# A change to a kernel

A Trainium2 kernel in raw Bass. Each change is traced through the code before it is run; then its result is given, and at the end why.

## The inputs

From the reference program:

~~~python
D_MODEL = 1024
BATCH = 1
SEQ = 512
DEPTH = 1
N_META = 16
BLOCK = 128
MLA_HEADS = 8
QK_NOPE = 64
QK_ROPE = 32
V_HEAD = 64
Q_LORA = 256
KV_LORA = 128
ROPE_THETA = 10000.0
MLA_WIDTH = MLA_HEADS * V_HEAD
CONV_CH = 512
CONV_K = 31
CONV_WIDTH = CONV_CH
MIX_WIDTH = MLA_WIDTH + CONV_WIDTH
IN_COLS = 2 * CONV_CH + Q_LORA + KV_LORA + QK_ROPE
N_KEYS = 128
N_EXPERTS = N_KEYS * N_KEYS
PEER_HEADS = 8
PEER_DK = 128
PEER_DK_HALF = PEER_DK // 2
PEER_TOPK = 16
PEER_CHUNK = 128
NORM_EPS = 1e-6
DEPTH_2 = 2
N_A_LAYERS = DEPTH_2 // 2
N_B_LAYERS = DEPTH_2 - N_A_LAYERS
CONV_WIDTH_2 = 3
FFN_HIDDEN = -(-8 * D_MODEL // (3 * 256)) * 256
N_HEADS = 16
N_KV_GROUPS = 4
HEADS_PER_GROUP = N_HEADS // N_KV_GROUPS
HEAD_DIM = 64
L_CMP = 32
D_CMP = 16
L_SLC = 64
N_SEL = 16
WINDOW = 512
CMP_HIDDEN = 256
Q_BLOCK = 64
N_KV_SETS = 6
RMS_EPS = 1e-5
NEG_INF = -1e30
FORCE_BONUS = 1e4
_drawn_inputs = setup_inputs
def setup_inputs(seed=0):
    out = dict(first_inputs(seed))
    for name, value in second_inputs(seed + 1).items():
        if name != "x":
            out[name + "_2"] = value
    return out
def setup_inputs(seed=0):
    import zlib
    import numpy as np
    out = dict(_drawn_inputs(seed))
    spreads = {}
    factors = {'g_q': 3.397,
     'b_conv_ln': 3.054,
     'g_out_attn': 3.25,
     'g_out_conv': 3.24,
     'g_ffn_norm': 7.147,
     'kv_norm_2': 8.0,
     'cmp_pe_k_2': 22.827,
     'cmp_pe_v_2': 60.604,
     'b_norm_2': 8.0,
     'f_norm_2': 3.506}
    for name, (base, spread) in spreads.items():
        noise = np.random.default_rng([zlib.crc32(name.encode()), seed]).standard_normal(out[name].shape)
        drawn = base * np.exp(spread * noise) if base else spread * noise
        out[name] = __import__('jax').numpy.asarray(drawn.astype(out[name].dtype))
    for name, factor in factors.items():
        out[name] = (out[name] * factor).astype(out[name].dtype)
    return out
~~~

## The kernel

This version passes the check below. Parts that the changes do not touch are left out, as marked.

~~~python
from contextlib import ExitStack
import numpy as np
import concourse.bass as bass
from concourse import mybir
F32 = mybir.dt.float32
F32R = mybir.dt.float32r
F16 = mybir.dt.float16
BF16 = mybir.dt.bfloat16
U32 = mybir.dt.uint32
ALU = mybir.AluOpType
ACT = mybir.ActivationFunctionType
AX = mybir.AxisListType.X
P = 128
D = 1024
DT = D // P
SEQ = 512
NMETA = 16
T1 = SEQ + NMETA
TL = 576
HT = T1 // 2
ST = SEQ // P
HEADS = 8
NOPE = 64
ROPE = 32
VH = 64
# ... lines 26 to 29 left out
CT = CC // P
CK = 31
# ... lines 32 to 40 left out
NG = 4
HPG = NH // NG
HD = 64
LC = 32
DC = 16
NC = (SEQ - LC) // DC + 1
# ... lines 47 to 64 left out
    def __init__(self, nc, ctx, prefix=""):
        self.nc, self.ctx, self.prefix, self.n = nc, ctx, prefix, 0
    def __call__(self, name, shape, dt=F32):
# ... lines 68 to 73 left out
class Count:
    def __init__(self, eng, sem):
        self.eng, self.sem, self.n = eng, sem, 0
    def step(self, ins):
        self.n += 1
        return ins.then_inc(self.sem, 1)
    def wait(self):
        self.eng.wait_ge(self.sem, self.n)
    def link(self, ins):
        self.step(ins)
        self.wait()
class Kit:
    def __init__(self, nc, t, ctx):
        self.nc, self.t, self.ctx = nc, t, ctx
        sb = Lined(nc, ctx)
        if nc.sbuf_base % LINE:
            sb("to_line", [P, (LINE - nc.sbuf_base % LINE) // 4])
        self.hT = sb("hT", [P, DT, T1])
        self.gains = sb("gains", [P, NGAIN])
        self.ones = sb("ones", [P, P])
        self.ident = sb("ident", [P, P])
        self.tri = sb("tri", [P, P])
        self.loaded = [ctx.enter_context(nc.semaphore(f"h_loaded{i}")) for i in range(DT // 2)]
        self.stored = ctx.enter_context(nc.semaphore("output_stored"))
        self.made = ctx.enter_context(nc.semaphore("ones_made"))
        self.feed = Feed(nc, ctx, sb, weights(t))
    def part(self, name):
        return Part(self.feed, name)
    def gain(self, name, j):
        c = GCOL[name] + j
        return self.gains[:, c:c + 1]
# ... lines 105 to 129 left out
class Stage:
    def __init__(self, kit, name):
        self.kit, self.nc, self.name = kit, kit.nc, name
        self.ctx = ExitStack()
        self.sems = []
# ... lines 135 to 142 left out
    def sb(self, name, shape, dt=F32):
        return Lined(self.nc, self.ctx, f"{self.name}_")(name, shape, dt)
    def banks(self, n=8):
        return self.ctx.enter_context(self.nc.psum_tensor(f"{self.name}_psum", [P, n, 512], F32))
    def sem(self, name):
        self.sems.append(self.nc.alloc_semaphore(f"{self.name}_{name}"))
        return self.sems[-1]
class Feed:
    SLOTS = 3
    def __init__(self, nc, ctx, sb, parts):
        self.at = nc.sbuf_base
        self.buf = sb("w", [P, self.SLOTS, D])
        self.hi = sb("w_hi", [P, self.SLOTS, D], F32R)
        self.lo = sb("w_lo", [P, self.SLOTS, D], F32R)
        self.into = [ctx.enter_context(nc.semaphore(f"w_in{i}")) for i in range(self.SLOTS)]
        self.rounded = ctx.enter_context(nc.semaphore("w_rounded"))
        self.split = ctx.enter_context(nc.semaphore("w_split"))
        self.done = ctx.enter_context(nc.semaphore("w_done"))
        self.tiles, self.first, self.count = [], {}, {}
        for name, tiles in parts:
            self.first[name], self.count[name] = len(self.tiles), len(tiles)
            self.tiles += tiles
        self.n_loaded = self.n_rounded = self.n_split = 0
        self.splitter = None
# ... lines 167 to 195 left out
    def __init__(self, feed, name):
        self.feed, self.first, self.count = feed, feed.first[name], feed.count[name]
# ... lines 198 to 213 left out
    return dict(folds=folds, by=by, key=key, rhs=rhs, ks=range(ks) if isinstance(ks, int) else ks, need=need, start=start, stop=stop)
class SplitLinear:
    def __init__(self, st, slots, tiles, part, name="lin"):
        self.slots, self.tiles, self.ring = slots, tiles, part
        assert part.count >= len(tiles)
        self.index, self.place = {}, []
        s = -1
        for n, x in enumerate(tiles):
            s += x["start"]
            self.place.append(s)
            if x["stop"]:
                self.index[x["key"]] = n
        self.done = part.feed.done
        self.free = [st.sem(f"{name}_free{i}") for i in range(len(slots))]
        self.uses = s + 1
    def run(self, pe, only=None):
# ... lines 230 to 274 left out
    def __init__(self, hi, lo):
        self.hi, self.lo = hi, lo
# ... lines 277 to 291 left out
    def __init__(self, parts):
        self.parts = parts
# ... lines 294 to 296 left out
    def __init__(self, st, name, src, dst, n, width, eps, gain, ps, parts, need=None, bufs=None, split=None):
        self.kit = st.kit
        self.src, self.dst, self.n, self.eps, self.gain = src, dst, n, eps, gain
        self.ps, self.parts, self.need, self.dim, self.split = ps, parts, need, n * P, split
        self.width = width
        sq, rs, tmp = bufs or (st.sb(f"{name}_sq", [P, 2, width]), st.sb(f"{name}_rs", [P, width]), None)
        if split is not None and tmp is None:
            tmp = st.sb(f"{name}_tmp", [P, 3, width])
        self.bufs = (sq, rs, tmp)
        self.sq, self.rs = sq[:, :, 0:width], rs[:, 0:width]
        self.tmp = None if tmp is None else tmp[:, :, 0:width]
        self.squared = st.sem(f"{name}_squared")
        self.summed = st.sem(f"{name}_summed")
        self.var = st.sem(f"{name}_var")
        self.root = st.sem(f"{name}_root")
        self.out = st.sem(f"{name}_out")
# ... lines 313 to 317 left out
    def on_act(self, act, meanwhile=None):
        self.squares(act)
        if meanwhile is not None:
            meanwhile()
        self.take_root(act)
# ... lines 323 to 333 left out
    def on_pe(self, pe):
        for j in range(self.n):
            pe.wait_ge(self.squared, j + 1)
            for i, x in enumerate(self.cols(self.sq[:, j % 2, :])):
                mm = pe.matmul(self.ps[:, i, 0:x.shape[-1]], self.kit.ones[:, :], x,
                               start=(j == 0), stop=(j == self.n - 1))
            mm.then_inc(self.summed, 1)
    def on_dve(self, dve, own):
        self.variance(dve)
        self.finish(dve, own)
# ... lines 344 to 359 left out
        to, at = split
# ... lines 361 to 372 left out
    def __init__(self, st, name, total, *args, **kw):
        super().__init__(st, name, *args, **kw)
        self.total = total
        self.added = st.sem(f"{name}_added")
# ... lines 377 to 387 left out
    def on_pe(self, pe):
        pe.wait_ge(self.added, self.n - 1)
        pe.matmul(self.ps[:, 0, 0:self.width], self.kit.ones[:, :], self.total[:, :], start=True, stop=True)\
          .then_inc(self.summed, self.n)
class Late:
    def __init__(self, st, name, src, n, eps, gain, ps, need=None, square_gain=None, like=None, bufs=None):
        self.kit, self.src, self.n, self.eps, self.gain = st.kit, src, n, eps, gain
        self.ps, self.need, self.square_gain = ps, need, square_gain
# ... lines 396 to 403 left out
        self.summed = st.sem(f"{name}_summed")
# ... lines 405 to 409 left out
        self.after = like
    def on_act(self, act, j0, j1):
        for j in range(j0, j1):
            if self.need is not None:
                act.wait_ge(self.need[0], self.need[1](j))
            if j >= 2:
                act.wait_ge(self.added, max(j - 1, 2))
            elif self.after is not None:
                act.wait_ge(self.after.added, self.n - 1 + j)
            if self.square_gain is None:
                act.activation(self.sq[:, j % 2, :], self.src(j), ACT.Square).then_inc(self.squared, 1)
            else:
                act.activation(self.sq[:, j % 2, :], self.src(j), ACT.Square, scale=self.square_gain(j)).then_inc(self.squared, 1)
# ... lines 423 to 433 left out
    def on_pe(self, pe):
        pe.wait_ge(self.added, self.n)
        pe.matmul(self.ps, self.kit.ones[:, :], self.total[:, :], start=True, stop=True).then_inc(self.summed, 1)
    def high_on_act(self, act, to, j0=0, j1=None):
# ... lines 438 to 441 left out
    def low_on_dve(self, dve, to, j0=0, j1=None):
# ... lines 443 to 459 left out
class Conv:
    def __init__(self, kit, src, acc):
        self.kit, self.src, self.acc = kit, src, acc
        self.taps = [0] * CT
        self.last = [0] * CT
    def new_stage(self):
        self.last = [0] * CT
    def run(self, dve, own, m, there=CT):
        for _ in range(m):
# ... lines 469 to 477 left out
            if k:
                ins = dve.scalar_tensor_tensor(out=acc, in0=src, scalar=w, in1=acc, op0=ALU.mult, op1=ALU.add)
# ... lines 480 to 490 left out
def front(kit, out):
    nc, t = kit.nc, kit.t
    with Stage(kit, "front") as st:
        ps = st.banks()
        hn = out["hn"]
        conv_in, conv = out["conv_in"], out["conv"]
# ... lines 497 to 524 left out
        tiles = []
# ... lines 526 to 540 left out
        with nc.Block() as block:
# ... lines 542 to 590 left out
            def _(act):
# ... lines 592 to 595 left out
                for key in order:
# ... lines 597 to 611 left out
                    elif kind == "q" and c < 2:
                        for e in range(4):
                            act.activation(out["qT"][0:NOPE, 4 * c + e, :],
                                           slot[e % 2 * NOPE:(e % 2 + 1) * NOPE, e // 2, :], ACT.Copy,
                                           scale=-DQ ** -0.5).then_inc(act_steps, 1)
# ... lines 617 to 645 left out
            def _(dve):
# ... lines 647 to 663 left out
                for key in order:
                    kind, c = key
# ... lines 666 to 713 left out
                    elif kind == "q" and c >= 2:
# ... lines 715 to 722 left out
                        for a in range(4):
                            own.step(dve.tensor_tensor(out["qT"][NOPE:DQ, 4 * (c - 2) + a, :],
                                                       rot[a * ROPE:(a + 1) * ROPE, 0, 0:SEQ],
                                                       rot[a * ROPE:(a + 1) * ROPE, 1, 0:SEQ], ALU.add))
                        own.wait()
# ... lines 728 to 881 stand in the diff
        rows_squared, rows_added = st.sem("rows_squared"), st.sem("rows_added")
        conv_done, ln_sum, centred, silu_done = (st.sem(n) for n in ("conv_done", "ln_sum", "centred", "silu_done"))
        total, squared4 = st.sb("total", [P, SEQ]), st.sb("squared4", [P, CT, SEQ])
        ln = SumNorm(st, "ln", total, lambda j: acc[:, j, :], lambda j: acc[:, j, :], CT, SEQ, EPS1,
                  lambda j: 1.0, ps[:, 6:7, :], 1, need=(centred, lambda j: j + 1),
                  bufs=(squared4, st.sb("ln_rs", [P, SEQ]), None))
        cn = SumNorm(st, "cn", total, lambda j: acc[:, j, :], lambda j: acc[:, j, :], CT, SEQ, EPS1,
# ... lines 889 to 896 stand in the diff
        assert conv.taps[on_tensor] == 0
        first = conv_steps + 1
        with nc.Block() as block:
            @block.tensor
            def _(pe):
                def mean():
                    pe.wait_ge(conv_done, CT - 1)
                    pe.matmul(ps[:, 6, :], kit.ones[:, :], total[:, :], start=True, stop=True).then_inc(ln_sum, 1)
                def sum_cn():
                    pe.wait_ge(ln.var, 1)
                    cn.on_pe(pe)
                def sum_ln():
                    pe.wait_ge(centred, 1)
# ... lines 910 to 916 stand in the diff
                    for k in range(2 * n, min(2 * (n + 1), CK)):
                        tap(k)
# ... lines 919 to 929 stand in the diff
                pool.wait_ge(rows_added, 1)
                pool.tensor_tensor(io["attn_sum"][:, :], io["attn_sum"][:, :], squares[:, 2, :], ALU.add).then_inc(rows_added, 1)
                pool.wait_ge(rows_added, 2)
            @block.scalar
            def _(act):
                def square(row):
                    act.wait_ge(at.s["flushed"], row + 1)
                    act.activation(squares[:, row, :], attn[:, row, :], ACT.Square).then_inc(rows_squared, 1)
                def silu():
                    for c in range(CT):
                        act.wait_ge(ln.out, c + 1)
                        act.activation(acc[:, c, :], acc[:, c, :], ACT.Silu, bias=kit.gain("b_conv_ln", c),
                                       scale=kit.gain("g_conv_ln", c)).then_inc(silu_done, 1)
                    cn.squares(act)
# ... lines 944 to 950 stand in the diff
                own, taps = Count(dve, own_sem), Count(dve, conv_sem)
                conv.new_stage()
                def centre():
                    dve.wait_ge(ln_sum, 1)
                    own.link(dve.tensor_scalar(mu[:, :], ps[:, 6, :], 1.0 / CC, None, ALU.mult))
                    for c in range(CT):
                        dve.tensor_tensor(acc[:, c, :], acc[:, c, :], mu[:, :], ALU.subtract).then_inc(centred, 1)
                    dve.wait_ge(centred, CT)
                def factor():
                    dve.wait_ge(cn.root, 1)
                    own.link(dve.reciprocal(cn.rs, cn.rs))
                steps = {first + 1: centre, first + 3: lambda: ln.sum_on_dve(dve), first + 5: lambda: ln.variance(dve),
# ... lines 963 to 965 left out
                def between(n):
                    if n < conv_steps:
                        conv.run(dve, taps, per_step)
                    if n == conv_steps:
                        taps.wait()
                        dve.wait_ge(diag_used, CK)
# ... lines 972 to 982 left out
HB = 8
QB = 16
QUAD = 8
DUP = 4
# ... lines 987 to 993 left out
def peer(kit, io):
# ... lines 995 to 997 left out
    with Stage(kit, "peer") as st:
        ps = st.banks()
# ... lines 1000 to 1002 left out
        def at(name, off, shape, dt=F32):
            return nc.alloc_sbuf_tensor_at(f"peer_{name}", shape, dt, offset=base + off)
        keys = at("keys", 0, [P, PH, NK])
        qT = at("qT", 4096, [P, PH, SEQ])
# ... lines 1007 to 1023 left out
        raw = Split(at("raw_hi", 20480, [P, DT, SEQ], F32R), at("raw_lo", 36864, [P, DT, SEQ], F32R))
# ... lines 1025 to 1059 left out
        groups[0]["row"] = nc.alloc_sbuf_tensor_at("peer_row_here0", [P, D], F32, offset=io["mixT_at"] + 12288)
        for g, x in enumerate(groups[1:]):
            x["row"] = st.sb(f"row_here{g + 1}", [P, D])
# ... lines 1063 to 1071 left out
        scored = st.sem("scored")
# ... lines 1073 to 1075 left out
        exped = st.sem("exped")
        ready = st.sem("gates_ready")
        turned = st.sem("turned")
# ... lines 1079 to 1101 left out
        summed = st.sem("gathered_sum_done")
# ... lines 1103 to 1107 left out
        PAIRS = (0, 2, 6)
# ... lines 1109 to 1120 left out
        tiles = [tile(("o", n), by=output(n)) for n in range(DT)]
# ... lines 1122 to 1148 left out
        with nc.Block() as block:
# ... lines 1150 to 1232 left out
                def score(r, half):
                    j = ROUTE[r]
                    pe.wait_ge(s_copied, 4 * r + 2 * half)
                    if r == scored_first:
                        pe.wait_ge(rows_copied, 1)
                    for h in range(PH):
                        lo = half * (P // 2)
                        mm = pe.matmul(ps[:, 4 + h // 4, (h % 4) * NK:(h % 4 + 1) * NK],
                                       qT[lo:lo + P // 2, h, j * P:(j + 1) * P], keys[lo:lo + P // 2, h, :],
                                       start=True, stop=True)
                    mm.then_inc(scored, 1)
                def turn(j):
                    pe.wait_ge(ready, j + 1)
                    if j:
                        pe.wait_ge(taken, 4 * j)
                    for i in range(3):
                        mm = pe.transpose(ps[:, 6, i * P:(i + 1) * P], three[:, i, :], kit.ident[:, :])
                    mm.then_inc(turned, 1)
# ... lines 1251 to 1372 left out
            def _(dve):
# ... lines 1374 to 1434 left out
                    own.step(dve.scalar_tensor_tensor(out=G[:, s % ROWS, :], in0=G[:, s % ROWS, :], scalar=1.0, in1=x["row"][:, :],
                                                      op0=ALU.mult, op1=ALU.mult, accum_out=dots[:, s:s + 1]))
# ... lines 1437 to 1568 left out
                def second_of(s):
# ... lines 1570 to 1576 left out
                    else:
                        ins = dve.scalar_tensor_tensor(out=acc[:, :], in0=G[:, u % ROWS, :], scalar=share[:, s:s + 1],
# ... lines 1579 to 1629 left out
        ps = st.banks()
        hn = Split(st.sb("hn_hi", [P, DT, SEQ], F32R), st.sb("hn_lo", [P, DT, SEQ], F32R))
# ... lines 1632 to 1635 left out
        both = st.sb("gains", [P, DT])
# ... lines 1637 to 1642 left out
        padded, copied, mixed, added = st.sem("padded"), st.sem("c_copied"), st.sem("mixed"), st.sem("added")
        own_sem = st.sem("vector_steps")
        tiles = []
# ... lines 1646 to 1741 left out
def ffn(kit, layer, final=None):
    nc, t = kit.nc, kit.t
    with Stage(kit, f"ffn{layer}") as st:
        ps = st.banks()
        hn = Split(st.sb("hn_hi", [P, DT, SEQ], F32R), st.sb("hn_lo", [P, DT, SEQ], F32R))
# ... lines 1747 to 1755 left out
        last = None
        if final is not None:
            last = Norm(st, "last", kit.real, kit.real, DT, SEQ, EPS2,
                        lambda j: kit.gain("final_norm_2", j), ps[:, 7:8, :], 1, need=(added, lambda j: j + 1),
                        bufs=(fn.sq, fn.rs, None))
        tiles = []
# ... lines 1762 to 1769 left out
        with nc.Block() as block:
# ... lines 1771 to 1810 left out
            def _(dve):
                own = Count(dve, own_sem)
# ... lines 1813 to 1835 left out
                for n in range(DT):
                    slot, free = lin.arrived(dve, ("d", n))
                    dve.tensor_tensor(kit.real(n), kit.real(n), slot[:, 0, :], ALU.add).then_inc(added, 1)
                    dve.wait_ge(added, n + 1)
                    dve.nop().then_inc(free, 1)
                if last is not None:
                    last.on_dve(dve, own)
def nsa_in(kit, io):
    nc, t = kit.nc, kit.t
    with Stage(kit, "nsain") as st:
        ps = st.banks()
# ... lines 1847 to 1853 stand in the diff
        pe2 = st.sb("pe2", [P, 2, LC])
        hid = st.sb("hid", [P, 2, NG * NC])
        hid4 = kn.sq[:, :, :].rearrange("p c (g n) -> p c g n", g=NG)
# ... lines 1857 to 1892 left out
        tiles = [tile(("k", n), x, need=(kn.split, lambda k: k + 1)) for n in range(8)]
# ... lines 1894 to 1903 left out
        with nc.Block() as block:
# ... lines 1905 to 1916 left out
            def _(pe):
                def hidden(kind):
                    pe.wait_ge(w1_in[kind], 16)
                    pe.wait_ge(x_made, kind + 1)
                    for c in range(2):
                        if kind:
                            pe.wait_ge(vcopied, c + 1)
# ... lines 1924 to 1930 stand in the diff
                    pe.wait_ge(side, n_side)
                    pe.wait_ge(hid_silu, 2)
                    for c in range(2):
                        mm = pe.matmul(ps[0:HD, 5, 0:NG * NC], w2[:, 0, c, :], hid[:, c, :], start=(c == 0), stop=(c == 1))
# ... lines 1935 to 1964 left out
            def _(act):
                own = Count(act, act_sem)
# ... lines 1967 to 1980 left out
                def sigmoids():
                    rounding(lin, act, "gates")
                    for j in range(ST):
                        act.activation(io["gate"][:, j, :], ps[:, 4, j * 3 * NH:(j + 1) * 3 * NH], ACT.Sigmoid,
                                       scale=rs_tok[:, j:j + 1]).then_inc(gcopied, 1)
                def value(j):
                    act.activation(io["v"][:, j, :, :].rearrange("p c d -> p (c d)"), ps[:, 4 + j, :], ACT.Copy,
                                   scale=rs_tok[:, j:j + 1]).then_inc(vcopied, 1)
# ... lines 1989 to 2006 left out
                for n in range(DT):
# ... lines 2008 to 2014 left out
                    if n == 1:
# ... lines 2016 to 2019 left out
                        for e in range(2):
                            act.activation(kc2.hi[e * HD:(e + 1) * HD, :, 0:NC], io["kc"][:, :, :], ACT.Copy).then_inc(kc_hi, 1)
# ... lines 2022 to 2030 left out
                    if n == 4:
                        for j in range(ST):
                            if j == 0:
                                act.wait_ge(vcopied, ST)
                            act.activation(v2[:, j, :, 0, :], io["v"][:, j, :, :], ACT.Copy).then_inc(kv_high, 1)
# ... lines 2036 to 2042 left out
            def _(dve):
                own = Count(dve, own_sem)
# ... lines 2045 to 2047 left out
                dve.tensor_scalar(rs_tok[:, :], ps[:, 6, 0:ST], 1.0 / D, EPS2, ALU.mult, ALU.add).then_inc(tok_var, 1)
# ... lines 2049 to 2051 left out
                for kind in range(2):
                    for n in range(2):
                        slot, free = lin.arrived(dve, ("k", 2 * kind + n))
                        for e in range(2):
                            g, half = 2 * n + e, slice(e * HD, (e + 1) * HD)
                            own.step(dve.tensor_tensor(raw[0:HD, g, :], slot[half, 0, :], rs[half, :], ALU.mult))
                            own.step(dve.tensor_tensor(raw[HD:P, g, 0:SEQ - 1], slot[half, 0, 1:SEQ], rs[half, 1:SEQ], ALU.mult))
                        own.wait()
                        dve.nop().then_inc(free, 1)
                    if kind == 0:
                        dve.wait_ge(tok_root, 1)
                        dve.reciprocal(rs_tok[:, :], rs_tok[:, :]).then_inc(tok_made, 1)
# ... lines 2064 to 2070 stand in the diff
                    dve.nop().then_inc(x_made, 1)
                for n in range(4, 8):
                    slot, free = lin.arrived(dve, ("k", n))
                    for e in range(2):
                        half = slice(e * HD, (e + 1) * HD)
                        dve.tensor_tensor(io["kT"][0:HD, (n - 4) // 2, 2 * (n % 2) + e, :], slot[half, 0, :], rs[half, :], ALU.mult)\
# ... lines 2077 to 2079 left out
                for j in range(DT):
                    dve.wait_ge(b_high, j + 1)
                    dve.scalar_tensor_tensor(out=hn.lo[:, j, :], in0=kit.real(j), scalar=kit.gain("b_norm_2", j),
                                             in1=hn.hi[:, j, :].bitcast(F32), op0=ALU.mult, op1=ALU.subtract).then_inc(b_out, 1)
# ... lines 2084 to 2090 left out
                for part in (kc2.hi, kc2.lo):
                    dve.memset(part[:, :, NC:KC].bitcast(F32), 0.0).then_inc(kc_lo, 1)
                for n in range(DT):
# ... lines 2094 to 2104 left out
                    if n == 2:
                        dve.wait_ge(kc_hi, 2)
                        for e in (1, 0):
                            lows(kc2.lo[e * HD:(e + 1) * HD, :, 0:NC], io["kc"][:, :, :], kc2.hi[0:HD, :, 0:NC]).then_inc(kc_lo, 1)
                    if n in (2, 3):
                        for b, g in [(n - 2, g) for g in range(NG)]:
                            dve.wait_ge(kv_high, 2 * (b * NG + g + 1))
# ... lines 2112 to 2130 left out
def nsa(kit, io):
    nc, t = kit.nc, kit.t
    with Stage(kit, "nsa") as st:
        ps = st.banks()
        q2, k2, v2, kc2 = io["q2"], io["k2"], io["v2"], io["kc2"]
        vc2 = nc.alloc_sbuf_tensor_at("nsa_vc_stacked", [P, HPG, NG, 2, HD], F32R, offset=io["v_at"])
        ident, reach, vis = io["ident"], io["reach"], io["vis"]
# ... lines 2138 to 2140 left out
        PR = 2 * NK5
        probs = st.sb("probs", [P, PR, SEQ])
        probs_c = st.sb("probs_c", [P, SEQ])
        XS = 4
        pt = Split(st.sb("pt_hi", [P, XS, SEQ], F32R), st.sb("pt_lo", [P, XS, SEQ], F32R))
# ... lines 2146 to 2151 left out
        scored, maxed, subbed = st.sem("scored"), st.sem("maxed"), st.sem("subbed")
        exped, exped_c = st.sem("exped"), st.sem("exped_c")
        turned_over, over_c_made, scaled = st.sem("turned_over"), st.sem("over_c_made"), st.sem("scaled")
        turned, pt_hi, pt_lo = st.sem("turned"), st.sem("pt_hi"), st.sem("pt_lo")
        summed, flushed, own_sem = st.sem("summed"), st.sem("flushed"), st.sem("vector_steps")
# ... lines 2157 to 2171 left out
        SB, TB = 3, 3
# ... lines 2173 to 2183 left out
        with nc.Block() as block:
# ... lines 2185 to 2212 left out
                def turn(n):
                    g, h, i = units[n]
                    bank = ps[:, SB + n % TB, :]
                    if n >= TB:
                        pe.wait_ge(pt_lo, n - TB + 1)
                    if h is None:
                        pe.wait_ge(scaled, segs_to[n])
                        for j in range(ST):
                            mm = pe.transpose(bank[:, j * P:(j + 1) * P], probs_c[:, j * P:(j + 1) * P], kit.ident[:, :])
                    else:
                        pe.wait_ge(scaled, segs_to[place[(h, 2 if i < 2 else 4)]])
                        for e, (b, j, kb) in enumerate(TURNS[i]):
                            slot, col = source(h, b, j, kb)
                            mm = pe.transpose(bank[:, e * P:(e + 1) * P], probs[:, slot, col:col + P], kit.ident[:, :])
                    mm.then_inc(turned, 1)
# ... lines 2228 to 2313 left out
            def _(dve):
# ... lines 2315 to 2318 left out
                def reduce(n):
                    g, h, i = units[n]
                    dve.wait_ge(scored, n + 1)
                    S = ps[:, n % SB, :]
# ... lines 2323 to 2365 left out
                def flush(n):
                    if units[n][2] != NK5 - 1:
                        return
                    h = units[n][1]
                    dve.wait_ge(lows_out, h + 1)
                    dve.tensor_tensor(io["attnT"][(h % 2) * HD:(h % 2 + 1) * HD, h // 2, :], ps[0:HD, SB + TB + h % 2, :],
                                      lows[:, h % 2, :], ALU.add).then_inc(flushed, 1)
# ... lines 2373 to 2390 left out
def nsa_out(kit, io):
    nc, t = kit.nc, kit.t
    with Stage(kit, "nsaout") as st:
        ps = st.banks()
        attn = Split(st.sb("attn_hi", [P, DT, SEQ], F32R), st.sb("attn_lo", [P, DT, SEQ], F32R))
# ... lines 2396 to 2400 left out
        with nc.Block() as block:
# ... lines 2402 to 2414 left out
            def _(dve):
                own = Count(dve, own_sem)
                attn.write_all(dve, own, io["attnT"], DT, split)
                for n in range(DT):
                    slot, free = lin.arrived(dve, ("o", n))
                    dve.tensor_tensor(kit.real(n), kit.real(n), slot[:, 0, :], ALU.add).then_inc(added, 1)
                    dve.wait_ge(added, n + 1)
                    dve.nop().then_inc(free, 1)
def build_program(nc, t, out, dump=None, upto=99):
    with ExitStack() as ctx:
        kit = Kit(nc, t, ctx)
        def done(n):
            if dump is not None and upto == n:
                dump(kit)
                return True
# ... lines 2430 to 2437 stand in the diff
            with ExitStack() as first:
                sb1 = Lined(nc, first)
                io["mixT_at"] = nc.sbuf_base
                io["mixT"] = sb1("mixT", [P, 2 * CT, SEQ])
# ... lines 2442 to 2489 left out
        ffn(kit, 1, final=out)
def constants():
# ... lines 2492 to 2502 left out
    tri = np.where(np.arange(P)[None, :] <= np.arange(P)[:, None], 0.0, -NEG).astype(f)
# ... lines 2504 to 2538 left out
    both = np.stack([rope, swap], axis=2).reshape(QL, 4 * P)
# ... lines 2540 to 2587 left out
~~~

## The check

Each version is built for the chip and then run in the instruction-level simulator with its race detector on. The run must end, and the outputs must be finite and agree with the reference within bounds. A version can fail by a data race, a semaphore race, a deadlock, NaN or inf, wrong values, a read of memory that it has not written, or a refusal by the build. The simulator fills memory that was never written with NaN and refuses most reads of bytes that still belong to an earlier tile.

## Change 1, to the kernel above

~~~diff
--- before.py
+++ after.py
@@ -728,154 +728,126 @@
                     if key in TAPS:
                         conv.run(dve, own, TAPS[key], there)
                 own.wait()
-class Attention:
-    def __init__(self, st, items, s_slots, pt_slots, o_slots, pcols, flush, lag=2):
-        self.items, self.st = items, st
-        self.ident = st.kit.ident
-        self.S, self.PT, self.O, self.flush = s_slots, pt_slots, o_slots, flush
-        self.lag = lag
-        self.R = lag + 2
-        self.pr = st.sb("probs", [P, self.R, pcols])
-        self.pts = st.sb("probsT", [P, 3, pt_slots[0].shape[-1]])
-        n = len(items)
-        self.nm = st.sb("nm", [P, 4])
-        self.ls = st.sb("ls", [P, 4])
-        self.rl = st.sb("rl", [P, 4])
-        names = ("scored", "maxed", "exped", "inverted", "scaled", "turned", "copied", "summed", "flushed", "steps", "extra")
-        self.s = {k: st.sem(k) for k in names}
-        self.last = {}
-        for i, it in enumerate(items):
-            self.last[it["bank"]] = i
-    def on_pe(self, pe, between=None, ahead=None):
-        it, s, n_items = self.items, self.s, len(self.items)
-        for n in range(n_items + self.lag + 1):
-            if n < n_items:
-                x = it[n]
-                if n >= len(self.S):
-                    pe.wait_ge(s["exped"], n - len(self.S) + 1)
-                for keys, col in x["ks"]:
-                    mm = pe.matmul(self.S[n % len(self.S)][:, col:col + keys.shape[-1]], x["q"], keys,
-                                   start=True, stop=True)
-                mm.then_inc(s["scored"], 1)
-            if ahead is not None:
-                ahead(n)
-            if self.lag <= n < n_items + self.lag:
-                m = n - self.lag
-                x = it[m]
-                pe.wait_ge(s["scaled"], m + 1)
-                if m >= len(self.PT):
-                    pe.wait_ge(s["copied"], m - len(self.PT) + 1)
-                pr = self.pr[:, m % self.R, :]
-                for j, (col, w, _) in enumerate(x["pts"]):
-                    mm = pe.transpose(self.PT[m % len(self.PT)][0:w, j * P:(j + 1) * P], pr[:, col:col + w],
-                                      self.ident[:, :])
-                mm.then_inc(s["turned"], 1)
-            if n >= self.lag + 1:
-                m = n - self.lag - 1
-                x = it[m]
-                pe.wait_ge(s["copied"], m + 1)
-                b = x["bank"]
-                if b >= len(self.O) and (m == 0 or it[m - 1]["bank"] != b):
-                    pe.wait_ge(s["flushed"], b - len(self.O) + 1)
-                pt = self.pts[:, m % 3, :]
-                for j, (_, w, v) in enumerate(x["pts"]):
-                    mm = pe.matmul(x["out"](self.O[b % len(self.O)]), v, pt[0:w, j * P:(j + 1) * P],
-                                   start=(x["start"] and j == 0), stop=(x["stop"] and j == len(x["pts"]) - 1))
-                mm.then_inc(s["summed"], 1)
-            if between is not None:
-                between(n)
-    def on_act(self, act, between=None):
-        it, s, n_items = self.items, self.s, len(self.items)
-        for n in range(n_items + self.lag + 1):
-            if n < n_items:
-                x = it[n]
+TURN_BEHIND, SUM_BEHIND = 6, 7
+ROW_AT = (0, NMETA + P, 512, 1024 - NMETA)
+KEY_TILES = (((0, 0), (0, 1), (0, 2), (0, 3)), ((ST, 0), (ST, 1), (ST, 2), (ST, 3)), ((1, 1), (1, 2), (1, 3)),
+             ((2, 2), (2, 3), (3, 3)))
+class HeadAttention:
+    def __init__(self, st, q, k, v, flat, turned_to, sums_to, probs, flush):
+        self.q, self.k, self.v, self.flush = q, k, v, flush
+        self.flat, self.PT, self.O, self.pr = flat, turned_to, sums_to, probs
+        self.ident, self.tri = st.kit.ident, st.kit.tri
+        self.n_items = HEADS * ST
+        self.wide = st.sb("mask_wide", [P, T1])
+        self.pts = st.sb("probsT", [P, 3, SEQ])
+        self.nm, self.ls, self.rl = (st.sb(name, [P, 4]) for name in ("nm", "ls", "rl"))
+        names = ("scored", "maxed", "exped", "inverted", "scaled", "turned", "copied", "summed", "flushed", "mask_made")
+        self.s = {name: st.sem(name) for name in names}
+    def row(self, n):
+        at = ROW_AT[n % ST]
+        return self.flat[:, at:at + NMETA + (n % ST + 1) * P]
+    def score(self, pe, n):
+        h, j = n // ST, n % ST
+        if n >= ST:
+            pe.wait_ge(self.s["exped"], n - ST + 1)
+        row, q = self.row(n), self.q[:, h, j * P:(j + 1) * P]
+        for a, b in ((0, NMETA), (NMETA, T1)) if j == ST - 1 else ((0, row.shape[-1]),):
+            mm = pe.matmul(row[:, a:b], q, self.k[:, h, a:b], start=True, stop=True)
+        mm.then_inc(self.s["scored"], 1)
+    def turn(self, pe, u):
+        h = u // ST
+        if u % ST == 0:
+            pe.wait_ge(self.s["scaled"], ST * (h + 1))
+        if u >= len(self.PT):
+            pe.wait_ge(self.s["copied"], u - len(self.PT) + 1)
+        for e, (kt, j) in enumerate(KEY_TILES[u % ST]):
+            lo, w = (NMETA + kt * P, P) if kt < ST else (0, NMETA)
+            mm = pe.transpose(self.PT[u % len(self.PT)][0:w, e * P:(e + 1) * P],
+                              self.pr[:, (ST * h + j) % 8, lo:lo + w], self.ident[:, :])
+        mm.then_inc(self.s["turned"], 1)
+    def add(self, pe, u):
+        h = u // ST
+        pe.wait_ge(self.s["copied"], u + 1)
+        if u % (2 * ST) == 0 and h // 2 >= len(self.O):
+            pe.wait_ge(self.s["flushed"], h // 2 - len(self.O) + 1)
+        to = self.O[h // 2 % len(self.O)][h % 2 * VH:(h % 2 + 1) * VH, :]
+        pt, e = self.pts[:, u % 3, :], 0
+        for kt in sorted({kt for kt, j in KEY_TILES[u % ST]}):
+            n = sum(k == kt for k, j in KEY_TILES[u % ST])
+            w = P if kt < ST else NMETA
+            mm = pe.matmul(to[:, SEQ - n * P:], self.v[0:w, kt, h * VH:(h + 1) * VH], pt[0:w, e * P:(e + n) * P],
+                           start=(kt == 0), stop=(kt == ST - 1))
+            e += n
+        mm.then_inc(self.s["summed"], 1)
+    def on_pe(self, pe, between, ahead):
+        for n in range(self.n_items + SUM_BEHIND):
+            if n < self.n_items:
+                self.score(pe, n)
+            ahead(n)
+            if TURN_BEHIND <= n < self.n_items + TURN_BEHIND:
+                self.turn(pe, n - TURN_BEHIND)
+            if SUM_BEHIND <= n:
+                self.add(pe, n - SUM_BEHIND)
+            between(n)
+    def on_act(self, act, between):
+        s = self.s
+        act.activation(self.wide[:, T1 - P:], self.tri[:, :], ACT.Copy).then_inc(s["mask_made"], 1)
+        for n in range(self.n_items + SUM_BEHIND + 2):
+            if n < self.n_items:
+                h, j = n // ST, n % ST
                 act.wait_ge(s["maxed"], n + 1)
-                if n >= self.R:
-                    act.wait_ge(s["turned"], n - self.R + 1)
-                act.activation(self.pr[:, n % self.R, 0:x["hi"] - x["lo"]], self.S[n % len(self.S)][:, x["lo"]:x["hi"]],
-                               ACT.Exp, bias=self.nm[:, n % 4:n % 4 + 1], scale=-1.0,
-                               accum_out=self.ls[:, n % 4:n % 4 + 1]).then_inc(s["exped"], 1)
-            if 0 <= n - 1 < n_items:
+                if h >= 2:
+                    act.wait_ge(s["turned"], ST * (h - 2) + min(j + 2, ST))
+                row = self.row(n)
+                act.activation(self.pr[:, n % 8, 0:row.shape[-1]], row, ACT.Exp, bias=self.nm[:, n % 4:n % 4 + 1],
+                               scale=-1.0, accum_out=self.ls[:, n % 4:n % 4 + 1]).then_inc(s["exped"], 1)
+            if 0 <= n - 1 < self.n_items:
                 m = n - 1
-                pr = self.pr[:, m % self.R, 0:it[m]["hi"] - it[m]["lo"]]
+                pr = self.pr[:, m % 8, 0:NMETA + (m % ST + 1) * P]
                 act.wait_ge(s["inverted"], m + 1)
                 act.activation(pr, pr, ACT.Copy, scale=self.rl[:, m % 4:m % 4 + 1]).then_inc(s["scaled"], 1)
-            if self.lag <= n < n_items + self.lag:
-                m = n - self.lag
-                x = it[m]
-                act.wait_ge(s["turned"], m + 1)
-                if m >= 3:
-                    act.wait_ge(s["summed"], m - 2)
-                runs = []
-                for j, (_, w, _) in enumerate(x["pts"]):
-                    if runs and runs[-1][2] == w:
-                        runs[-1][1] = j + 1
-                    else:
-                        runs.append([j, j + 1, w])
-                for i, (a, b, w) in enumerate(runs):
-                    c = act.activation(self.pts[0:w, m % 3, a * P:b * P],
-                                       self.PT[m % len(self.PT)][0:w, a * P:b * P], ACT.Copy)
-                    if i < len(runs) - 1:
-                        c.then_inc(s["extra"], 1)
-                        self.extra = self.extra + 1
-                        act.wait_ge(s["extra"], self.extra)
-                c.then_inc(s["copied"], 1)
-            for b, i in self.last.items():
-                if i + self.lag + 1 == n:
-                    act.wait_ge(s["summed"], i + 1)
-                    self.flush(act, b, self.O[b % len(self.O)]).then_inc(s["flushed"], 1)
-            if between is not None:
-                between(n)
-    extra = 0
-    def on_dve(self, dve, between=None):
-        it, s, n_items = self.items, self.s, len(self.items)
-        own = Count(dve, s["steps"])
-        back = self.lag - 1
-        for n in range(n_items + self.lag + 3):
-            m = n - back
-            if n < n_items:
-                x = it[n]
-                S = self.S[n % len(self.S)]
+            u = n - TURN_BEHIND
+            if 0 <= u < self.n_items:
+                act.wait_ge(s["turned"], u + 1)
+                if u >= 3:
+                    act.wait_ge(s["summed"], u - 2)
+                tiles = KEY_TILES[u % ST]
+                w, c = (P if tiles[0][0] < ST else NMETA), len(tiles) * P
+                act.activation(self.pts[0:w, u % 3, 0:c], self.PT[u % len(self.PT)][0:w, 0:c], ACT.Copy)\
+                   .then_inc(s["copied"], 1)
+            u = n - SUM_BEHIND - 1
+            if u >= 0 and u % (2 * ST) == 2 * ST - 1:
+                hp = u // (2 * ST)
+                act.wait_ge(s["summed"], u + 1)
+                self.flush(act, hp, self.O[hp % len(self.O)]).then_inc(s["flushed"], 1)
+            between(n)
+    def on_dve(self, dve, between):
+        s = self.s
+        dve.wait_ge(s["mask_made"], 2)
+        for n in range(self.n_items + SUM_BEHIND + 2):
+            if n < self.n_items:
+                row = self.row(n)
                 dve.wait_ge(s["scored"], n + 1)
-                col, mask = x["mask"]
-                own.step(dve.tensor_tensor(S[:, col:col + mask.shape[-1]], S[:, col:col + mask.shape[-1]], mask,
-                                           ALU.add))
-                masked = own.n
-            if 0 <= m < n_items:
+                dve.tensor_tensor_reduce(out=row, in0=row, in1=self.wide[:, T1 - row.shape[-1]:], scale=1.0, scalar=3e38,
+                                         op0=ALU.add, op1=ALU.min, accum_out=self.nm[:, n % 4:n % 4 + 1])\
+                   .then_inc(s["maxed"], 1)
+            if 0 <= n - 1 < self.n_items:
+                m = n - 1
                 c = slice(m % 4, m % 4 + 1)
                 dve.wait_ge(s["exped"], m + 1)
                 if m >= 4:
                     dve.wait_ge(s["scaled"], m - 3)
                 dve.reciprocal(self.rl[:, c], self.ls[:, c]).then_inc(s["inverted"], 1)
-            if n < n_items:
-                cn = slice(n % 4, n % 4 + 1)
-                dve.wait_ge(own.sem, masked)
-                dve.tensor_reduce(self.nm[:, cn], S[:, x["lo"]:x["hi"]], AX, ALU.min).then_inc(s["maxed"], 1)
-            if between is not None:
-                between(n)
+            between(n)
 def mla(kit, io):
     nc = kit.nc
     with Stage(kit, "mla") as st:
         ps = st.banks()
         flat = ps[:, :, :].rearrange("p b n -> p (b n)")
         attn = io["mixT"]
-        items = []
-        off = 512 - NMETA
-        for hp in range(HEADS // 2):
-            for j in range(ST):
-                for h in (2 * hp, 2 * hp + 1):
-                    keys = (j + 1) * P
-                    items.append(dict(
-                        q=io["qT"][:, h, j * P:(j + 1) * P],
-                        ks=[(io["kT"][:, h, 0:NMETA], off), (io["kT"][:, h, NMETA:NMETA + keys], 512)],
-                        lo=off, hi=512 + keys, mask=(512 + j * P, kit.tri[:, :]),
-                        pts=[(NMETA + i * P, P, io["v"][:, i, h * VH:(h + 1) * VH]) for i in range(j + 1)]
-                        + [(0, NMETA, io["v"][0:NMETA, ST, h * VH:(h + 1) * VH])],
-                        out=lambda o, e=h % 2, j=j: o[e * VH:(e + 1) * VH, j * P:(j + 1) * P],
-                        bank=hp, start=True, stop=True))
-        at = Attention(st, items, [flat[:, 0:1024], flat[:, 1024:2048]], [flat[:, 2048:2048 + 640]],
-                       [ps[:, 7, :]], T1,
-                       lambda act, b, o: act.activation(attn[:, b, :], o, ACT.Copy))
+        probs = nc.alloc_sbuf_tensor_at("mla_probs", [P, 8, T1], F32, offset=io["hn_hi_at"])
+        at = HeadAttention(st, io["qT"], io["kT"], io["v"], flat, [ps[:, 3, :], ps[:, 4, :]], [ps[:, 5, :], ps[:, 7, :]], probs,
+                           lambda act, b, o: act.activation(attn[:, b, :], o, ACT.Copy))
         conv, acc = io["conv"], io["mixT"][:, CT:2 * CT, :]
         mu = st.sb("mu", [P, SEQ])
         squares = st.sb("squares", [P, CT - 1, SEQ])
@@ -889,8 +861,8 @@
                   lambda j: kit.gain("g_out_conv", j), ps[:, 6:7, :], 1, need=(silu_done, lambda j: j + 1),
                   bufs=ln.bufs)
         own_sem, conv_sem = st.sem("vector_steps"), st.sem("conv_steps")
-        DIAGS, on_tensor = 8, CT - 1
-        diag = st.sb("tap_diagonals", [P, DIAGS, P])
+        on_tensor = CT - 1
+        diag = nc.alloc_sbuf_tensor_at("mla_tap_diagonals", [P, CK, P], F32, offset=io["hn_lo_at"])
         diag_made, diag_used = st.sem("diagonals_made"), st.sem("diagonals_used")
         conv_steps = 18
         per_step = -(-(CK * (CT - 1) - sum(conv.taps)) // conv_steps)
@@ -910,7 +882,7 @@
                     ln.on_pe(pe)
                 def tap(k):
                     pe.wait_ge(diag_made, k + 1)
-                    pe.matmul(ps[:, 6, :], diag[:, k % DIAGS, :], io["conv_in"][:, on_tensor, NMETA + k:NMETA + k + SEQ],
+                    pe.matmul(ps[:, 6, :], diag[:, k, :], io["conv_in"][:, on_tensor, NMETA + k:NMETA + k + SEQ],
                               start=(k == 0), stop=(k == CK - 1)).then_inc(diag_used, 1)
                 steps = {first: mean, first + 4: sum_ln, first + 10: sum_cn}
                 def some_taps(n):
@@ -919,11 +891,10 @@
                 at.on_pe(pe, lambda n: steps[n]() if n in steps else None, some_taps)
             @block.gpsimd
             def _(pool):
+                pool.memset(at.wide[:, 0:T1 - P], 0.0).then_inc(at.s["mask_made"], 1)
                 for k in range(CK):
-                    if k >= DIAGS:
-                        pool.wait_ge(diag_used, k - DIAGS + 1)
-                    pool.tensor_scalar(diag[:, k % DIAGS, :], kit.ident[:, :], kit.gain("conv_w", k * CT + on_tensor), None,
-                                       ALU.mult).then_inc(diag_made, 1)
+                    pool.tensor_scalar(diag[:, k, :], kit.ident[:, :], kit.gain("conv_w", k * CT + on_tensor), 1.0,
+                                       ALU.mult, ALU.mult).then_inc(diag_made, 1)
                 pool.wait_ge(rows_squared, 2)
                 pool.tensor_tensor(io["attn_sum"][:, :], squares[:, 0, :], squares[:, 1, :], ALU.add).then_inc(rows_added, 1)
                 pool.wait_ge(rows_squared, 3)
@@ -944,7 +915,7 @@
                 steps = {first + 2: lambda: ln.squares(act), first + 6: lambda: ln.take_root(act), first + 8: silu,
                          first + 12: lambda: cn.take_root(act)}
                 for row in range(CT - 1):
-                    steps[8 * row + 7 + at.lag + 3] = lambda row=row: square(row)
+                    steps[8 * row + 7 + SUM_BEHIND + 2] = lambda row=row: square(row)
                 at.on_act(act, lambda n: steps[n]() if n in steps else None)
             @block.vector
             def _(dve):
@@ -1847,7 +1818,7 @@
         hn = Split(st.sb("hn_hi", [P, DT, SEQ], F32R), st.sb("hn_lo", [P, DT, SEQ], F32R))
         kn = Late(st, "kn", kit.real, DT, EPS2, lambda j: kit.gain("kv_norm_2", j), ps[:, 7, :])
         rs_tok = st.sb("rs_tok", [P, ST])
-        X = nc.alloc_sbuf_tensor_at("nsain_X", [P, 2, 2, NG, SEQ // DC, DC // 2], F32, offset=io["q2_at"])
+        X = nc.alloc_sbuf_tensor_at("nsain_X", [P, 2, 2, DC // 2, NG, SEQ // DC], F32, offset=io["q2_at"])
         raw = nc.alloc_sbuf_tensor_at("nsain_raw", [P, NG, SEQ], F32, offset=io["q2_at"] + 16 * 1024)
         w1 = nc.alloc_sbuf_tensor_at("nsain_w1", [P, LC // 2, CH], F32, offset=io["k_hi_at"])
         w2 = st.sb("w2", [P, 2, 2, HD])
@@ -1924,7 +1895,7 @@
                         for m in range(LC // 2):
                             win, r = m // (DC // 2), m % (DC // 2)
                             mm = pe.matmul(ps[:, 6 + c, 0:NG * NC], w1[:, m, c * P:(c + 1) * P],
-                                           X[:, kind, win, :, win:win + NC, r], start=(m == 0), stop=(m == LC // 2 - 1))
+                                           X[:, kind, win, r, :, win:win + NC], start=(m == 0), stop=(m == LC // 2 - 1))
                     mm.then_inc(hid_done, 1)
                 def kept_keys():
                     pe.wait_ge(vcopied, ST)
@@ -2064,7 +2035,8 @@
                     for win in range(2):
                         for g in range(NG):
                             own.step(dve.tensor_tensor(
-                                X[:, kind, win, g, :, :], raw[:, g, :].rearrange("p (n r) -> p n r", r=DC)[:, :, 0:DC:2],
+                                X[:, kind, win, :, g, :].rearrange("p r n -> p n r"),
+                                raw[:, g, :].rearrange("p (n r) -> p n r", r=DC)[:, :, 0:DC:2],
                                 pe2[:, kind, win * DC:(win + 1) * DC:2].unsqueeze(1)
                                 .to_broadcast([P, SEQ // DC, DC // 2]), ALU.add))
                     own.wait()
@@ -2430,8 +2402,11 @@
             return False
         with ExitStack() as late:
             sb = Lined(nc, late)
-            xh, xl = sb("xn_hi", [P, DT, TL], F32R), sb("xn_lo", [P, DT, TL], F32R)
-            io = {"hn": Split(xh[:, :, 0:T1], xl[:, :, 0:T1]),
+            hi_at = nc.sbuf_base
+            xh = sb("xn_hi", [P, DT, TL], F32R)
+            lo_at = nc.sbuf_base
+            xl = sb("xn_lo", [P, DT, TL], F32R)
+            io = {"hn_hi_at": hi_at, "hn_lo_at": lo_at, "hn": Split(xh[:, :, 0:T1], xl[:, :, 0:T1]),
                   "idx_at": nc.sbuf_base, "idx": sb("idx", [P, 2, P, DUP], F16), "gate": sb("gate", [P, 2, P, DUP], F16)}
             io["attn_sum"] = nc.alloc_sbuf_tensor_at("attn_sum", [P, SEQ], F32, offset=io["idx_at"])
             io["xn"] = Split(io["hn"].hi[:, :, 0:SEQ], io["hn"].lo[:, :, 0:SEQ])
~~~

### Trace

1. The hunks, in order.
- `Attention` becomes `HeadAttention`. Score rows sit in PSUM at `ROW_AT`, transposes in banks 3 and 4, sums in banks 5 and 7. There are eight probability slots, a widened mask, `tensor_tensor_reduce`, and a new semaphore, `mask_made`.
- `mla` places `probs` at `hn_hi_at` and 31 diagonals at `hn_lo_at`.
- PE `tap` indexes `diag[:, k, :]`. The Pool loop loses its `diag_used` waits, gains a memset, and uses two-operation `tensor_scalar`.
- ACT's square steps move.
- `nsain` changes X's layout for its writer and its reader.
- `build_program` records two addresses.

2. Placement. `probs` needs 8*528*4 = 16896 bytes. `xn_hi` holds 8*576*4 = 18432. `diag` needs 31*128*4 = 15872 against the same 18432. `hi_at = nc.sbuf_base` is taken just before the allocation, the idiom already used for `idx_at`. The printed mla lines never read `hn`; the remaining lines are left out. Stage allocations shrink: the old probs, the larger `probsT` and the old diagonals go, while `wide` adds 2112 bytes. Space is no concern.

3. Mask. Pool writes `wide[:, 0:400]` and ACT copies `tri` into 400:528. Each increments `mask_made` once, and DVE waits for 2, which needs both. A row of length L uses `wide[:, 528-L:]`, so its last 128 columns meet `tri`. For L=144 the slice begins at 384: 16 zeros, then the triangle. Q carries the negative scale, so masked entries are large positive, the min gives minus the maximum, and `scale=-1.0` restores the sign. The reduce has one PSUM input and one SBUF input, within the Trainium skill's limit of one PSUM tensor input on VectorE. The output is fp32.

4. Are the small buffers reused safely? At n=4, DVE writes `nm[0]` after scored 5; that score waited for exped 1, so ACT has read it. `ls[0]` is rewritten by exp 4, after ACT itself waited for inverted 3. `rl[0]` is rewritten at m=4 after scaled 1. All close.

5. Probability slots: item n=8 (h=2, j=0) writes slot 0 after turned 2. Row j=0 is read only in units 0 and 1. For j=1 the readers end at unit 2 (wait 3), and for j=2 and j=3 at unit 3 (wait 4). `min(j + 2, ST)` matches all four. The PE reads `(ST*h+j) % 8`, the slot that ACT wrote.

6. Sums. Unit 0 is key tile 0 over all 512 columns with start. Unit 1 is the meta tile, with v[0:16, 4]. Unit 2 is tile 1 over `to[:, 128:]`. Unit 3 is tile 2 over 256: and tile 3 over 384:, with stop. Odd heads use partitions 64 to 127, so their start clears other quadrants' bits. Bank reuse at u=16 waits for flushed 1, which ACT issues at n=15. These values agree with the attention sum.

7. Can the three loops block each other? PE trip 6 turns unit 0, needing scaled 4; items 0 to 3 were scored on trips 0 to 3. ACT trip 8 needs turned 2, issued on PE trip 7. The copy of u on ACT trip u+6 needs the sum of u-3, issued on PE trip u+4. The flush for u=31 is on ACT trip 39 of 0..40, and the last sum is on PE trip 38. PE steps 19, 23 and 29 lie inside the range. Square steps become 16, 24 and 32, one trip after their flushes at 15, 23 and 31, and collide with none of ACT's 21, 25, 27, 31. No cycle appears in the printed lines.

8. Diagonals: each k now has its own slot, so removal of `if k >= DIAGS` leaves no reuse. `tap` still waits for diag_made k+1. The extra multiply by 1.0 does not alter a value.

9. X. The size is unchanged. The write permutes `[r, n]` to `[n, r]`, shape 32 by 8, matching `raw` with step 2 and `pe2`. The read `X[:, kind, win, r, :, win:win + NC]` covers 31 of 32 columns at either win. The same elements are paired as before.

10. Score rows in PSUM. Rows occupy columns 0..144, 144..416, 512..912 and 1008..1536. With 512 columns per bank, rows 0 and 1 both lie in bank 0. Row 2 and the first 16 columns of row 3 share bank 1. Old slots 0:1024 and 1024:2048 shared no bank. What separates PE writing row 1 from DVE working on row 0? `score` waits only `if n >= ST`, so item 1 has no exped or maxed wait. DVE starts row 0 on scored 1. The taps in `ahead(0)` wait for Pool's diagonals, which delays PE but orders nothing against DVE's row 0.

11. Steady state repeats it. Score 4 waits for exped 1 and writes row 0 in bank 0, while DVE or ACT may be on row 1 (item 1), whose exped 2 is not awaited. ACT's exp of item 0 waits for maxed 1 while DVE's reduce of item 1 waits for scored 2. Those two engines are also unordered in bank 0, across all partitions. Rows 2 and 3 repeat the pattern in bank 1 at items 2 and 3.

12. Does disjoint addressing save it? The Trainium skill's PSUM page says any two of TensorE, ScalarE and VectorE in one bank and quadrant at once raise `PSUM_COLLISION` even on disjoint columns, and that guarding must be by bank, not address. The bytes themselves are race-free: score n+4 waits for exp n. The fault therefore exists only at bank granularity, and no semaphore closes it.

13. Weighing: masks, slots, sums, waits, overlays and X all close on printed lines. The bank sharing in `ROW_AT` does not, and it arises from the first head on. It ranks first. What stays uncertain is whether the race detector judges PSUM by bank or only by bytes; judged by bytes, the version would be expected to pass. The forecast is a PSUM bank conflict between PE's score of row 1 and DVE's in-place reduction of row 0.

Verdict before the run: it fails with a data race (chance of passing: 42 in 100).

### Result

The version failed with a data race.

~~~text
PsumBankConflict: PSUM bank conflict (core 0): PE WRITE(mla_psum) and the earlier DVE WRITE(mla_psum) both use PSUM bank 0, partitions 0-31, and nothing orders them: the earlier instruction is DVE instruction #86 and engine PE is only synchronized with DVE instructions through #85.
Prior Instruction I-2013 : DVE TENSOR_TENSOR_REDUCE_ADD_MIN wait:S[mla_scored]>=1 out=[dt.float32@mla_psum_set:[[4096, 128], [1, 144]], dt.float32@mla_nm_set:[[4, 128], [1, 1]]] in=[dt.float32@mla_psum_set:[[4096, 128], [1, 144]], dt.float32@mla_mask_wide_set+384:[[528, 128], [1, 144]], 300000000000000000000000000000000000000, 1] isa_opcode=174 verify=True op_name=TENSOR_TENSOR_REDUCE_ADD_MIN rd1_en=True subdim=0 shape=CustomDveShape.TTSS imm2=0.0 row=1 perf_max=0 stateful=False 
Current Instruction I-1322 :  PE Matmult out=[dt.float32@mla_psum_set+144:[[4096, 128], [1, 272]]] in=[dt.float32@kT_set:[[4224, 96], [1, 272]], dt.float32@qT_set+128:[[4096, 96], [1, 128]]] start_tensor_calc=True stop_tensor_calc=True tile_size=(128, 128) tile_position=(0, 0)  update:S[mla_scored]++1
~~~

## Trying a fix

Steps 10 to 12 found this fault. DVE instruction #86 (I-2013) reduces row 0, 144 columns of bank 0, while PE's I-1322 writes row 1 at `mla_psum_set+144`; PE is synchronized only through #85. A repair must give every row in `ROW_AT` its own banks, as waits would serialize rows.

~~~diff
--- before.py
+++ after.py
@@ -730,5 +730,5 @@
                 own.wait()
 TURN_BEHIND, SUM_BEHIND = 6, 7
-ROW_AT = (0, NMETA + P, 512, 1024 - NMETA)
+ROW_AT = (0, 512, 1024, 2048 - NMETA)
 KEY_TILES = (((0, 0), (0, 1), (0, 2), (0, 3)), ((ST, 0), (ST, 1), (ST, 2), (ST, 3)), ((1, 1), (1, 2), (1, 3)),
              ((2, 2), (2, 3), (3, 3)))
@@ -847,5 +847,5 @@
         attn = io["mixT"]
         probs = nc.alloc_sbuf_tensor_at("mla_probs", [P, 8, T1], F32, offset=io["hn_hi_at"])
-        at = HeadAttention(st, io["qT"], io["kT"], io["v"], flat, [ps[:, 3, :], ps[:, 4, :]], [ps[:, 5, :], ps[:, 7, :]], probs,
+        at = HeadAttention(st, io["qT"], io["kT"], io["v"], flat, [ps[:, 5, :]], [ps[:, 7, :]], probs,
                            lambda act, b, o: act.activation(attn[:, b, :], o, ACT.Copy))
         conv, acc = io["conv"], io["mixT"][:, CT:2 * CT, :]
~~~

Rows take banks 0, 1, 2 and 3 with 4; transposes take 5, taps and norms keep 6, sums take 7. Each row's PE, DVE and ACT accesses are then chained by scored, maxed and exped. The new risk is single buffering: `turn(u)` awaits copied u, issued one trip earlier, and `add(8)` awaits flushed 1 on ACT trip 15, whose needs PE meets before that add. No cycle follows. A hidden later fault remains possible. Chance of passing: 77 in 100.

The patched version passed the check.

The pass confirms that separate banks for the rows cure the fault. The two edits ran together, and not on a chip. "must give every row" and "waits would serialize rows" overstate: ordering the engines' turns in each shared bank would also do, and items in separate banks could still overlap. Given up are the second transpose bank and the second sum bank, so each transpose waits for the copy just before it.

## Why change 1 failed

The rule is the PSUM skill page's: keep TensorE, VectorE and ScalarE apart by bank and quadrant, not by address. Before the change the score slots `flat[:, 0:1024]` and `flat[:, 1024:2048]` had two banks each, and PE refilled a slot only after the exp of the item two before, so neighbouring items never shared a bank.

A chip would be harmed if the accesses overlap in time: by that page even disjoint columns of one bank and quadrant raise `PSUM_COLLISION`, with wrong reads or dropped writes (not run).

The trace in hindsight. Step 10 decided it, and step 12 supplied the bank rule. The recounted row bounds, the waits for scored, turned and copied, the flush trips 15, 23, 31 and 39, and the byte sizes agree with the code. The result settles the doubt of step 13: the detector judges PSUM by bank and partitions, not by bytes alone. The pairs of step 11, and rows 2 and 3 in bank 1, are not named by the message; the patched version separates them too. Step 2 on readers of `hn` and step 7 on deadlock rested partly on left-out lines; the patched version's pass found no fault in either, with one transpose bank and one sum bank.

To carry over. When PSUM tiles are packed closer together, map every column range to its 512-column fp32 bank and require an ordering between engines for each pair sharing a bank and quadrant, even if their columns are disjoint.
